# A change to a kernel

A Trainium2 kernel in raw Bass. Each change is traced through the code before it is run; then its result is given, and at the end why.

## The inputs

From the reference program:

~~~python
D_MODEL = 1024
BATCH = 1
SEQ = 256
DEPTH = 2
PLE_DIM = 256
N_NORMS = 6
EPS = 1e-6
D_RNN = 1024
N_RNN_BLOCKS = 16
RNN_BLOCK = D_RNN // N_RNN_BLOCKS
CONV_WIDTH = 4
LRU_C = 8.0
N_DIFF_HEADS = 8
DIFF_HEAD_DIM = 64
DIFF_V_DIM = 2 * DIFF_HEAD_DIM
D_QK = N_DIFF_HEADS * 2 * DIFF_HEAD_DIM
D_ATTN = N_DIFF_HEADS * DIFF_V_DIM
ROPE_THETA = 10000.0
Q_BLOCK = 128
D_FF = 3584
N_EXPERTS = 8
TOP_K = 2
N_DENSE_LAYERS = (DEPTH + 1) // 2
N_MOE_LAYERS = DEPTH // 2
D_IN = 2 * D_RNN + 2 * D_QK + D_ATTN + 2 * D_MODEL
SPLIT_POINTS = (D_RNN, 2 * D_RNN, 2 * D_RNN + D_QK, 2 * D_RNN + 2 * D_QK,
                2 * D_RNN + 2 * D_QK + D_ATTN, 2 * D_RNN + 2 * D_QK + D_ATTN + D_MODEL)
kernel_name = 'hybrid_rglru_diffattn_moe_block'
~~~

The reference program's inputs, by name, type and shape:

~~~text
x: float32 [1, 256, 1024]
p: float32 [2, 1, 256, 256]
positions: int32 [1, 256]
norm_g: float32 [2, 6, 1024]
w_in: float32 [2, 1024, 7168]
conv_w: float32 [2, 4, 1024]
conv_b: float32 [2, 1024]
lru_wa: float32 [2, 16, 64, 64]
lru_ba: float32 [2, 1024]
lru_wx: float32 [2, 16, 64, 64]
lru_bx: float32 [2, 1024]
lru_lam: float32 [2, 1024]
diff_lambda: float32 [2, 4, 64]
subln_g: float32 [2, 128]
w_proj_a: float32 [2, 1024, 1024]
w_proj_b: float32 [2, 1024, 1024]
w_out: float32 [2, 1024, 1024]
ffn_w_gate: float32 [1, 1024, 3584]
ffn_w_up: float32 [1, 1024, 3584]
ffn_w_down: float32 [1, 3584, 1024]
router_w: float32 [1, 1024, 8]
moe_w_gate: float32 [1, 8, 1024, 3584]
moe_w_up: float32 [1, 8, 1024, 3584]
moe_w_down: float32 [1, 8, 3584, 1024]
ple_w_proj: float32 [2, 256, 1024]
ple_w_gate: float32 [2, 1024, 1024]
~~~

## The kernel

This version passes the check below. Parts that the changes do not touch are left out, as marked.

~~~python
import math
from contextlib import ExitStack
import numpy as np
import concourse.bass as bass
from concourse import mybir
ALU = mybir.AluOpType
ACT = mybir.ActivationFunctionType
AX = mybir.AxisListType
F32 = mybir.dt.float32
F32R = mybir.dt.float32r
I32 = mybir.dt.int32
P = 128
D = 1024
SEQ = 256
DEPTH = 2
KT = D // P
BLK = SEQ // P
PLE = 256
PKT = PLE // P
N_NORMS = 6
EPS = 1e-6
HEADS = 8
HD = 64
D_FF = 3584
FT = D_FF // P
EXPERTS = 8
NEG = -1e30
TOKENS = P
MAX_EXTRA = 3
MAX_JOBS = EXPERTS + MAX_EXTRA
CH = 2048
RAW = 6
HC = CH // 2
SPL = 3
MIX = 40
GU = 28
FFN = 42
# ... lines 38 to 40 left out
BASE = (0, GATE0 + 4)
PLEP1 = BASE[1] + MIX
MOE0 = PLEP1 + 1
GROUP = (1, 2, 3, 4, 0, 5, 6)
N_LD0, N_LD1, N_LD2 = 2, 7, 3
U7 = 9
SCATTER = (1, 4, 8, 12)
TURN_W = 16
GATHER = (31, 33, 35, 37)
assert FFN % RAW == 0 and FFN % SPL == 0
def bass_hybrid_rglru_diffattn_moe(nc, x, p, positions, norm_g, w_in, conv_w, conv_b, lru_wa, lru_ba, lru_wx,
# ... lines 52 to 55 left out
    with ctx:
        base0 = 16512
        cursor = [base0]
        def at(name, off, shape, dt=F32):
            return nc.alloc_sbuf_tensor_at(name, shape, dt, offset=off)
        def keep(name, shape, dt=F32):
            off = cursor[0]
            size = 4 * int(np.prod(shape[1:]))
            cursor[0] = off + (size + 31) // 32 * 32
            return at(name, off, shape, dt)
# ... lines 66 to 68 left out
        X = keep("X", [P, BLK, D])
        PF = keep("PF", [P, DEPTH, PKT, SEQ])
        IDENT = keep("IDENT", [P, P])
        SWAP = keep("SWAP", [P, P])
        ONES = keep("ONES", [P, P])
        BEFORE = keep("BEFORE", [P, P])
        IOTA = keep("IOTA", [P, P])
        MASK = keep("MASK", [P, SEQ])
        COS = keep("COS", [P, SEQ])
        SIN = keep("SIN", [P, SEQ])
        V1 = keep("V1", [P, 98])
        V2 = keep("V2", [P, P])
        SPLAM = keep("SPLAM", [P, DEPTH * KT])
        GSUB = keep("GSUB", [P, DEPTH])
        NLAM = keep("NLAM", [P, DEPTH])
        EPSC = keep("EPSC", [P, 1])
        RW = keep("RW", [P, KT, EXPERTS])
        SQJ = keep("SQJ", [P, 512])
        RINV = keep("RINV", [P, SEQ])
        STAT = keep("STAT", [P, 24])
        JUNK = keep("JUNK", [P, 1])
        SM = keep("SM", [P, 144])
        RT = keep("RT", [P, 14, BLK, EXPERTS])
        AMX = keep("AMX", [P, 2, 4])
        ASUM = keep("ASUM", [P, 2, 4])
        AR = keep("AR", [P, 2, 4])
        JR = keep("JR", [P, BLK, MAX_JOBS + 1])
        JC = keep("JC", [P, BLK, MAX_JOBS + 1])
        JINFO = keep("JINFO", [P, 4], I32)
        arena = cursor[0]
        KB = 1024
        end = 229344
        a0 = arena
        HH = at("HH", a0, [P, KT, SEQ], F32R)
        HL = at("HL", a0 + 8 * KB, [P, KT, SEQ], F32R)
        o_rin = a0 + 16 * KB
        RIN = at("RIN", o_rin, [P, KT, SEQ + 3])
        o_bd = o_rin + 8 * KB + 128
        BD = at("BD", o_bd, [P, 2, KT, P])
        YAH = at("YAH", o_rin, [P, KT, SEQ], F32R)
        YAL = at("YAL", o_bd, [P, KT, SEQ], F32R)
        o_rt = o_bd + 8 * KB
        T2 = at("T2", o_rt, [P, KT, SEQ])
        IG = at("IG", o_rt + 8 * KB, [P, KT, SEQ])
        SC = at("SC", o_bd, [P, 2, 3 * SEQ])
        WT = at("WT", o_rt, [P, 2, 3 * P])
        OSQ = at("OSQ", o_rt + 8 * KB, [P, 2, SEQ])
        o_gel = o_rt + 16 * KB
        GEL = at("GEL", o_gel, [P, KT, SEQ])
        SGB = at("SGB", o_gel, [P, KT, SEQ])
        U = at("U", o_gel, [P, KT, SEQ])
        SQ = at("SQ", o_gel, [P, KT, SEQ])
        o_q = o_gel + 8 * KB
        Q = at("Q", o_q, [P, KT, SEQ])
        K = at("K", o_q + 8 * KB, [P, KT, SEQ])
        V = at("V", o_q + 16 * KB, [P, BLK, D])
        o_sga = o_q + 24 * KB
        SGA = at("SGA", o_sga, [P, KT, SEQ])
        QT = at("QT", o_sga, [P, 2, 2, SEQ])
        QS = at("QS", o_sga + 4 * KB, [P, 2, SEQ])
        COSR = at("COSR", o_sga + 6 * KB, [P, SEQ])
        SINR = at("SINR", o_sga + 7 * KB, [P, SEQ])
        top = o_sga + 8 * KB
        assert top <= end, (top, end)
        OALL, MSALL = Q, K
        YBH, YBL = HH, HL
        FH = at("FH", a0 + 16 * KB, [P, FT, SEQ], F32R)
        FL = at("FL", a0 + 44 * KB, [P, FT, SEQ], F32R)
        FS = at("FS", a0 + 72 * KB, [P, 2, 512])
        FA = at("FA", a0 + 76 * KB, [P, 2, 512])
        PP = (at("PP0", o_sga, [P, BLK, D]), at("PP1", o_q + 16 * KB, [P, BLK, D]))
        PHI = at("PHI", o_rt + 12 * KB, [P, PKT, SEQ], F32R)
        PLO = at("PLO", o_rt + 14 * KB, [P, PKT, SEQ], F32R)
        GROW = (at("GROW0", o_q, [P, D]), at("GROW1", a0 + 72 * KB, [P, D]), at("GROW2", o_q + 8 * KB, [P, D]),
                at("GROW3", o_q, [P, D]), at("GROW4", o_q + 12 * KB, [P, D]), at("GROW5", o_q + 8 * KB, [P, D]))
        ZG = (at("ZG0", o_q + 4 * KB, [P, D]), at("ZG1", a0 + 76 * KB, [P, D]), at("ZG2", o_q + 12 * KB, [P, D]),
              at("ZG3", o_q + 4 * KB, [P, D]), at("ZG4", a0 + 52 * KB, [P, D]), at("ZG5", o_q + 12 * KB, [P, D]))
        Z = (at("Z0", o_q, [P, BLK, D]), at("Z1", a0 + 16 * KB, [P, BLK, D]))
        HF = at("HF", o_rt, [P, KT, SEQ])
        HROW = at("HROW", o_rt + 8 * KB, [P, D])
        HTOK = at("HTOK", o_gel, [P, BLK, D])
        HTH = at("HTH", a0, [P, BLK, D], F32R)
        HTL = at("HTL", a0 + 8 * KB, [P, BLK, D], F32R)
        XGH = at("XGH", a0 + 16 * KB, [P, KT, TOKENS], F32R)
        XGL = at("XGL", a0 + 20 * KB, [P, KT, TOKENS], F32R)
        ATH = at("ATH", a0 + 24 * KB, [P, FT, TOKENS], F32R)
        ATL = at("ATL", a0 + 38 * KB, [P, FT, TOKENS], F32R)
        o_m = a0 + 52 * KB
        FACC = at("FACC", o_q, [P, BLK, D])
        o_m = o_sga
        MS = at("MS", a0 + 52 * KB, [P, 2, 512])
        DSEL = at("DSEL", o_m, [P, BLK, TOKENS], F32R)
        DC = at("DC", o_m + 1 * KB, [P, BLK, TOKENS])
        S = at("S", o_m + 2 * KB, [P, SEQ])
        JT = at("JT", o_m + 3 * KB, [P, 2 + 2 * BLK, MAX_EXTRA, EXPERTS])
        MA = at("MA", o_q + 8 * KB, [P, 2, 512])
        Y = at("Y", o_m + 4 * KB, [P, D])
        assert a0 + 56 * KB <= o_q
        PT = at("PT", o_rt, [P, DEPTH * BLK, PLE])
        R1 = at("R1", o_rt + 4 * KB, [98, P])
        R2 = at("R2", o_rt + 5 * KB, [P, P])
        DL = at("DL", o_rt + 6 * KB, [P, DEPTH * 4, HD])
        POSI = at("POSI", o_gel, [P, SEQ], I32)
        POSF = at("POSF", o_gel + KB, [P, SEQ])
        TT = at("TT", o_gel + 2 * KB, [P, 4, SEQ])
        IFR = at("IFR", o_gel + 6 * KB, [P, 1])
        def ssz(b, h):
            return STAT[:, 2 * b + h:2 * b + h + 1]
        def ssx(b, h):
            return STAT[:, 4 + 2 * b + h:5 + 2 * b + h]
        def stat(i, b):
            return STAT[:, 8 + 2 * i + b:9 + 2 * i + b]
        BZ, DZ, RZ, BX, DX, RC = range(6)
        B = [ctx.enter_context(nc.psum_tensor(f"bank{i}", [P, 512], F32)) for i in range(8)]
        def sem(name):
            return ctx.enter_context(nc.semaphore(name))
# ... lines 185 to 265 left out
        s_pl = sem("s_pl")
        s_pp = sem("s_pp")
        s_pz = sem("s_pz")
        s_pg = sem("s_pg")
# ... lines 270 to 291 left out
        def eva(layer, c):
            return 12 * layer + c - 3
        def evd(layer, c):
            return 24 * layer + (c + 1 if c < 4 else c - 11)
        def by_scalar(c):
            return 4 <= c < 16
        def rows(w):
            return w.rearrange("(k p) n -> p k n", p=P)
        def half(h):
            return slice(512 * h, 512 * h + 512)
        def order(n, b, h):
            return 2 * b + h + 1 if n in (1, 4) else 2 * h + b + 1
        def zcount(n, b, h):
            return 4 * n + order(n, b, h)
        def xcount(n, b, h):
            return 4 * n + 2 * b + h + 1
        def pcount(n, b, h):
            return {2: 0, 4: 4, 5: 8}[n] + order(n, b, h)
        def hcount(m, b, h):
            return 4 * (m if m < 4 else m - 1) + (2 * h + b + 1 if m == 0 else 2 * b + h + 1)
        def tcount(m, b, h):
            return 4 * m + (2 * h + b + 1 if m == 0 else 2 * b + h + 1)
        block = ctx.enter_context(nc.Block())
        Z_BANK = ((4, 5), (6, 7))
        PP_BANK = ((0, 4), (1, 5))
        T_BANK = (((4, 6), (5, 7)), ((2, 3), (2, 3)), ((2, 3), (2, 3)), ((6, 7), (6, 7)), ((2, 3), (2, 3)),
                  ((6, 7), (6, 7)))
        G_BANK = (7, 2, 3, 7)
        @block.sync
        def _(sp):
            def load(b, jobs, src, k):
                if isinstance(jobs, int) and b + FFN * jobs < RAW:
                    pass
                else:
                    sp.wait_ge(s_lo, 2 * (b - RAW + 1) + 2 * FFN * jobs)
                sp.dma_start(raw[b % RAW][:, :].rearrange("p (k n) -> p k n", k=k), src).then_inc(s_w[b % RAW], 16)
            def mixer(layer):
                b = BASE[layer]
                wi = rows(w_in[layer])
                for c in range(28):
                    if layer == 0 and c == 1:
                        sp.wait_ge(s_ld1, 16 * N_LD1)
                    if layer == 0 and c == 2:
                        sp.dma_start(DL[:, :, :],
                                     diff_lambda.rearrange("l j d -> (l j) d").partition_broadcast(P)).then_inc(s_ld2, 16)
                        sp.dma_start(PT[:, :, :], p.rearrange("l b (k t) d -> t (l b k) d", t=P)).then_inc(s_ld2, 16)
                        sp.dma_start(RW[:, :, :], rows(router_w[0])).then_inc(s_ld2, 16)
                    col = GROUP[c // 4] * D + (c % 4) * 256
                    load(b + c, 0, wi[:, :, col:col + 256], 8)
                for n, w in enumerate((w_proj_a, w_proj_b)):
                    for c in range(4):
                        load(b + 28 + 4 * n + c, 0, rows(w[layer])[:, :, 256 * c:256 * c + 256], 8)
                quarters(b + 36, 0, w_out[layer])
            def quarters(b, jobs, w):
                for c in range(4):
                    kk = 4 * (c % 2)
                    load(b + c, jobs, rows(w)[:, kk:kk + 4, half(c // 2)], 4)
            def embed(b, layer):
                load(b, 0, rows(ple_w_proj[layer]), 2)
            def expert(jobs, e):
                wg, wu, wd = (w[0, bass.ds(e, 1)].rearrange("a (k p) n -> p (a k) n", p=P)
                              for w in (moe_w_gate, moe_w_up, moe_w_down))
                for f in range(7):
                    for n, w in enumerate((wg, wu)):
                        for h in range(2):
                            load(MOE0 + 4 * f + 2 * n + h, jobs, w[:, 4 * h:4 * h + 4, 512 * f:512 * f + 512], 4)
                for d in range(14):
                    load(MOE0 + GU + d, jobs, wd[:, 2 * d:2 * d + 2, :], 2)
# ... lines 360 to 396 left out
        def _(pool):
            pool.memset(IDENT[:, :], 0.0).then_inc(s_pool, 1)
            pool.memset(SWAP[:, :], 0.0).then_inc(s_pool, 1)
            pool.memset(ONES[:, :], 1.0).then_inc(s_pool, 1)
            pool.memset(BEFORE[:, :], 1.0).then_inc(s_pool, 1)
            pool.memset(MASK[:, :], 0.0).then_inc(s_pool, 1)
# ... lines 403 to 421 left out
            def gates(layer):
                for kind, w in enumerate((lru_wa, lru_wx)):
                    pairs = w[layer].rearrange("(t h) c d -> h c t d", h=2)
                    for h in range(2):
                        pool.dma_start(BD[HD * h:HD * h + HD, kind, :, HD * h:HD * h + HD], pairs[h]).then_inc(s_bd, 16)
            pool.wait_ge(s_bdz, 1)
            gates(0)
            def gain_row(dst, layer, n, s):
                pool.dma_start(dst[:, :], norm_g[layer, n:n + 1].partition_broadcast(P)[:, 0, :]).then_inc(s, 16)
# ... lines 431 to 452 left out
        def _(act):
            chain = [0]
            def link(ins):
                chain[0] += 1
                ins.then_inc(s_ac, 1)
                act.wait_ge(s_ac, chain[0])
            for s, n in ((m_s, 2), (m_y0, 1)):
                act.sem_inc(s, n)
            def load(dst, src, s):
                act.dma_start(dst, src).then_inc(s, 16)
# ... lines 463 to 471 left out
            def hi(b, jobs=0):
                act.wait_ge(s_w[b % RAW], 16 * (b // RAW + 1) + 16 * (FFN // RAW) * jobs)
                for e in range(2):
                    if not (isinstance(jobs, int) and b + FFN * jobs < SPL):
                        act.wait_ge(s_pe, 2 * (b - SPL) + e + 1 + 2 * FFN * jobs)
                    r = slice(HC * e, HC * e + HC)
                    nc.scalar.activation(whi[b % SPL][:, r], raw[b % RAW][:, r], ACT.Copy).then_inc(s_hi, 1)
            def gcol(layer, n, t):
                i = (layer * N_NORMS + n) * KT + t
                return V1[:, i:i + 1]
            squared = []
            def square(src, sums, s):
                if squared:
                    act.wait_ge(*squared[-1])
                nc.scalar.activation(SQJ[:, :], src, ACT.Square, accum_out=sums).then_inc(s, 1)
                squared.append((s, sum(1 for done, _ in squared if done is s) + 1))
# ... lines 488 to 503 left out
            def root_z(n, b):
                act.wait_ge(s_zb, 2 * n + b + 1)
                act.wait_ge(s_zq, zcount(n, b, 1))
                nc.scalar.activation(stat(DZ, b), ssz(b, 1), ACT.Sqrt, bias=stat(BZ, b),
                                     scale=1.0 / D).then_inc(s_zs, 1)
            def square_x(m, b):
                for h in range(2):
                    if m:
                        act.wait_ge(s_xn, xcount(m - 1, b, h))
                    else:
                        act.wait_ge(s_ldx[b], 16)
                    square(X[:, b, half(h)], ssx(b, h), s_xq)
            def root_x(m, b):
                act.wait_ge(s_xb, 2 * m + b + 1)
                act.wait_ge(s_xq, 4 * m + 2 * b + 2)
                nc.scalar.activation(stat(DX, b), ssx(b, 1), ACT.Sqrt, bias=stat(BX, b),
                                     scale=1.0 / D).then_inc(s_xs, 1)
            def gained(m, b, h, dst, s):
                layer, n = m // 3, 2 * (m % 3)
                act.wait_ge(s_tp, tcount(m, b, h))
                bank = B[T_BANK[m][b][h]]
                for i in range(4):
                    t = 4 * h + i
                    ins = nc.scalar.activation(dst[:, t, P * b:P * b + P], bank[:, P * i:P * i + P], ACT.Copy,
                                               scale=gcol(layer, n, t))
                ins.then_inc(s, 1)
            def high(m, b, h):
                gained(m, b, h, HH, s_hh)
# ... lines 532 to 537 left out
            nc.scalar.activation(SIN[:, :], TT[:, 0, :], ACT.Sin).then_inc(s_r1, 1)
            nc.scalar.activation(COS[:, :], TT[:, 1, :], ACT.Sin).then_inc(s_r1, 1)
            act.wait_ge(s_tq, 1)
            nc.scalar.activation(V1[:, :], B[3][:, 0:98], ACT.Copy).then_inc(s_tc, 1)
# ... lines 542 to 548 left out
            def constants():
                act.wait_ge(s_c0, 1)
                nc.scalar.activation(SM[:, 0:16], SM[:, 16:32], ACT.Exp).then_inc(s_c1, 1)
                nc.scalar.activation(SM[:, 64:68], SM[:, 68:72], ACT.Exp).then_inc(s_c1, 1)
                for n in range(2):
                    act.wait_ge(s_tq, 2 + n)
                    nc.scalar.activation(PF[:, n, :, :], B[4 + n][:, :].rearrange("p (t s) -> p t s", t=2),
                                         ACT.Copy).then_inc(s_tc, 1)
            tables = [0]
            def table(f):
                if tables[0]:
                    act.wait_ge(s_tb, tables[0])
                tables[0] += 1
                nc.scalar.activation(JUNK[:, :], EPSC[:, :], f).then_inc(s_tb, 1)
            def pair(t, i):
                return t[:, 2 * i:2 * i + 2, :]
            def bank2(n):
                return B[n][:, :].rearrange("p (t s) -> p t s", t=2)
            def gate_functions(layer, j):
                for t in (2 * j, 2 * j + 1):
                    act.wait_ge(s_gt, KT * layer + t + 1)
                    bank = B[3 if t % 2 == 0 else 7]
                    col = layer * KT + t
                    link(nc.scalar.activation(T2[:, t, :], bank[:, 0:SEQ], ACT.Sigmoid, bias=V2[:, 80 + col:81 + col]))
                    nc.scalar.activation(IG[:, t, :], bank[:, SEQ:], ACT.Sigmoid, bias=V2[:, 96 + col:97 + col])
                    if layer == 0 and t == 0:
                        act.wait_ge(s_c2, 1)
                    ins = nc.scalar.activation(T2[:, t, :], T2[:, t, :], ACT.Tanh, scale=SPLAM[:, col:col + 1])
                    ins.then_inc(s_ga, 1)
# ... lines 578 to 670 left out
            def split_p(layer):
                nc.scalar.activation(PHI[:, :, :], PF[:, layer, :, :], ACT.Copy).then_inc(s_ph, 1)
            def embed(layer, b, h):
                if (b, h) == (1, 1):
                    act.wait_ge(s_pe, 2 * ((PP0, PLEP1)[layer] + 1))
                else:
                    act.wait_ge(s_pz, 3 * layer + 2 * b + h + 1)
                nc.scalar.activation(PP[layer][:, b, half(h)], B[PP_BANK[b][h]][:, :], ACT.Copy).then_inc(s_pp, 1)
            def gate(layer, jobs, b, h):
                n = 3 * layer + 2
                if b == 0:
                    act.wait_ge(s_z, (10 if layer else 6) + h)
                else:
                    act.wait_ge(s_pe, 2 * ((MOE0 if layer else GATE0) + 2 * h + 2) + 2 * FFN * jobs)
                act.wait_ge(s_rc, 2 * n + b + 1)
                nc.scalar.activation(Z[layer][:, b, half(h)], B[PP_BANK[b][h]][:, :], ACT.Sigmoid,
                                     scale=stat(RC, b)).then_inc(s_pg, 1)
# ... lines 688 to 868 left out
        def _(dve):
            chain = [0]
            def mark(ins):
                chain[0] += 1
                ins.then_inc(s_dc, 1)
                return chain[0]
            def link(ins):
                dve.wait_ge(s_dc, mark(ins))
            v = nc.vector
            def pair(t, i):
                return t[:, 2 * i:2 * i + 2, :]
            def bank2(n):
                return B[n][:, :].rearrange("p (t s) -> p t s", t=2)
            def lo(b, jobs=0):
                for e in range(2):
                    lo_half(b, e, jobs)
            def lo_half(b, e, jobs=0):
                dve.wait_ge(s_hi, 2 * b + e + 1 + 2 * FFN * jobs)
                r = slice(HC * e, HC * e + HC)
                v.tensor_tensor(wlo[b % SPL][:, r], raw[b % RAW][:, r], whi[b % SPL][:, r].bitcast(F32),
                                ALU.subtract).then_inc(s_lo, 1)
            for s, n in ((f_g, 2), (f_a, 2), (m_a, 2), (m_tl, 1), (m_y1, 1)):
                dve.sem_inc(s, n)
            def gcol(layer, n, t):
                i = (layer * N_NORMS + n) * KT + t
                return V1[:, i:i + 1]
            def rest(m, b, h):
                layer, n = m // 3, 2 * (m % 3)
                dve.wait_ge(s_hh, hcount(m, b, h))
                bank = B[T_BANK[m][b][h]]
                for i in range(4):
                    t = 4 * h + i
                    ins = v.scalar_tensor_tensor(out=HL[:, t, P * b:P * b + P], in0=bank[:, P * i:P * i + P],
                                                 scalar=gcol(layer, n, t), in1=HH[:, t, P * b:P * b + P].bitcast(F32),
                                                 op0=ALU.mult, op1=ALU.subtract)
                ins.then_inc(s_hl, 1)
            def bias_z(n, b):
                dve.wait_ge(s_zq, zcount(n, b, 0))
                v.tensor_scalar(stat(BZ, b), ssz(b, 0), 1.0 / D, EPS, ALU.mult, ALU.add).then_inc(s_zb, 1)
            def bias_x(m, b):
                dve.wait_ge(s_xq, 4 * m + 2 * b + 1)
                v.tensor_scalar(stat(BX, b), ssx(b, 0), 1.0 / D, EPS, ALU.mult, ALU.add).then_inc(s_xb, 1)
            def inverse_x(m, b):
                dve.wait_ge(s_xs, 2 * m + b + 1)
                v.reciprocal(stat(RC, b), stat(DX, b)).then_inc(s_rc, 1)
            def inverse_row(i, bank):
                dve.wait_ge(s_rt, i)
                link(v.tensor_copy(RINV[:, :], B[bank][:, 0:SEQ]))
            last_g = [0, 0]
            def gain_z(n, b, h):
                if n in (0, 1, 3):
                    dve.wait_ge(s_zq, zcount(n, b, h))
                    src = B[Z_BANK[b][h]][:, :]
                else:
                    dve.wait_ge(s_zp, pcount(n, b, h))
                    src = (FACC if n == 4 else Z[n // 3])[:, b, half(h)]
                dve.wait_ge(s_g, 16 * (n + 1))
                if b == 1:
                    dve.wait_ge(s_xn, xcount(n, 0, h))
                last_g[h] = mark(v.tensor_tensor(ZG[n][:, half(h)], src, GROW[n][:, half(h)], ALU.mult))
            def add_z(n, b):
                dve.wait_ge(s_zs, 2 * n + b + 1)
                link(v.reciprocal(stat(RZ, b), stat(DZ, b)))
                for h in range(2):
                    dve.wait_ge(s_dc, last_g[h])
                    v.scalar_tensor_tensor(out=X[:, b, half(h)], in0=ZG[n][:, half(h)], scalar=stat(RZ, b),
                                           in1=X[:, b, half(h)], op0=ALU.mult, op1=ALU.add).then_inc(s_xn, 1)
            def scaled(dst, src):
                return v.tensor_tensor(dst, src, RINV[:, :].unsqueeze(1).to_broadcast([P, 2, SEQ]), ALU.mult)
# ... lines 938 to 956 left out
            def input_gates(layer):
                dve.wait_ge(s_ga, KT * (layer + 1))
                v.tensor_tensor(IG[:, :, :], IG[:, :, :], U[:, :, :], ALU.mult).then_inc(s_iu, 1)
            def recurrence_input(layer, i):
                if i == 0:
                    dve.wait_ge(s_den, layer + 1)
                    dve.wait_ge(s_sq, layer + 1)
                    dve.wait_ge(s_iu, layer + 1)
                link(v.reciprocal(T2[:, i, :], T2[:, i, :]))
                link(v.scalar_tensor_tensor(out=SQ[:, i, :], in0=SQ[:, i, :], scalar=2.0, in1=T2[:, i, :],
                                            op0=ALU.mult, op1=ALU.mult))
                v.tensor_tensor(IG[:, i, :], IG[:, i, :], SQ[:, i, :], ALU.mult).then_inc(s_bl, 1)
            def scan(layer, g):
                dve.wait_ge(s_bl, KT * layer + 4 * g + 4)
                dve.wait_ge(s_al, 2 * layer + g + 1)
                for i in range(4 * g, 4 * g + 4):
                    ins = v.tensor_tensor_scan(RIN[:, i, 3:], T2[:, i, :], IG[:, i, :], 0.0, ALU.mult, ALU.add)
                link(ins)
            def tables_scaled(layer):
                if layer == 0:
                    dve.wait_ge(s_r1, 2)
                v.tensor_tensor(COSR[:, :], COS[:, :], RINV[:, :], ALU.mult)
                link(v.tensor_tensor(SINR[:, :], SIN[:, :], RINV[:, :], ALU.mult))
            def rotate(layer, i):
                n = 8 * layer + i
                dst = pair(Q, i) if i < 4 else pair(K, i - 4)
                cos, sin = (t[:, :].unsqueeze(1).to_broadcast([P, 2, SEQ]) for t in (COSR, SINR))
                dve.wait_ge(s_qs, n + 1)
                v.tensor_tensor(QS[:, :, :], bank2(6), sin, ALU.mult)
                link(v.tensor_tensor(dst, QT[:, i % 2, :, :], cos, ALU.mult))
                v.tensor_tensor(dst, dst, QS[:, :, :], ALU.add).then_inc(s_qr, 1)
# ... lines 988 to 1014 left out
            def normalise_heads(layer, g):
                ms, o = (t[:, 4 * g:4 * g + 4, :] for t in (MSALL, OALL))
                dve.wait_ge(s_os, 2 * layer + g + 1)
                v.scalar_tensor_tensor(out=o, in0=o, scalar=GSUB[:, layer:layer + 1], in1=ms, op0=ALU.mult,
                                       op1=ALU.mult).then_inc(s_yf, 1)
            def split_heads(layer, g):
                dve.wait_ge(s_ybh, 2 * layer + g + 1)
                r = lambda t: t[:, 4 * g:4 * g + 4, :]
                v.tensor_tensor(r(YBL), r(OALL), r(YBH).bitcast(F32), ALU.subtract).then_inc(s_yb, 1)
# ... lines 1024 to 1112 left out
            def split_p(layer):
                dve.wait_ge(s_ph, layer + 1)
                v.tensor_tensor(PLO[:, :, :], PF[:, layer, :, :], PHI[:, :, :].bitcast(F32),
                                ALU.subtract).then_inc(s_pl, 1)
            def embedded(layer, b, h):
                i = 4 * layer + order(2, b, h)
                dve.wait_ge(s_pp, 4 * layer + 4)
                dve.wait_ge(s_pg, i)
                z = Z[layer][:, b, half(h)]
                v.tensor_tensor(z, z, PP[layer][:, b, half(h)], ALU.mult).then_inc(s_zp, 1)
# ... lines 1123 to 1269 left out
            def tokens(b):
                for h in range(2):
                    v.scalar_tensor_tensor(out=HTOK[:, b, half(h)], in0=X[:, b, half(h)], scalar=stat(RC, b),
                                           in1=HROW[:, half(h)], op0=ALU.mult, op1=ALU.mult).then_inc(r_ht, 1)
# ... lines 1274 to 1279 left out
            def rt(n):
                return RT[:, n, :, :]
            def rt1(n):
                return RT[:, n, :, 0:1]
            def wide(n):
                return RT[:, n, :, 0:1].to_broadcast([P, BLK, EXPERTS])
# ... lines 1286 to 1302 left out
            def tokens_rest(n):
                dve.wait_ge(r_th, n + 1)
                r = (slice(None), n // 2, half(n % 2))
                v.tensor_tensor(HTL[r[0], r[1], r[2]], HTOK[r[0], r[1], r[2]], HTH[r[0], r[1], r[2]].bitcast(F32),
                                ALU.subtract).then_inc(r_tl, 1)
# ... lines 1308 to 1313 left out
            def selection(col, sem_):
                for b in range(BLK):
                    ins = v.tensor_scalar(DSEL[:, b, :], IOTA[:, :], JR[:, b, col], None, ALU.is_equal)
                ins.then_inc(sem_, 1)
# ... lines 1318 to 1333 left out
            def each(row):
                return row.unsqueeze(1).to_broadcast(shape)
# ... lines 1336 to 1397 left out
            def combined(i):
                dve.wait_ge(m_p7, 4 + U7 * jobs + i + 1)
                f = FACC[:, i // 2, half(i % 2)]
                v.tensor_tensor(f, f, B[i][:, :], ALU.add).then_inc(s_zp, 1)
# ... lines 1402 to 1435 left out
        def _(pe):
            mm = nc.tensor.matmul
            def three(dst, w, x, sl_w, sl_x, weights_stay, start, stop):
                wh, wl = w[0][sl_w], w[1][sl_w]
                xh, xl = x[0][sl_x], x[1][sl_x]
                terms = ((wh, xh), (wh, xl), (wl, xh)) if weights_stay else ((xh, wh), (xh, wl), (xl, wh))
                for n, (a, b) in enumerate(terms):
                    ins = mm(dst, a, b, start=start and n == 0, stop=stop and n == 2, skip_group_check=True)
                return ins
            A = slice(None)
            def wslot(b):
                return whi[b % SPL], wlo[b % SPL]
            def split(b, e, jobs=0, turns=0):
                pe.wait_ge(s_lo, 2 * b + e + 1 + 2 * FFN * jobs + 24 * turns)
            def chunk8(b, x, bank, ready=None, jobs=0, turns=0):
                for k in range(KT):
                    if k % 4 == 0:
                        split(b, k // 4, jobs, turns)
                    if ready:
                        ready(k)
                    for t in range(2):
                        ins = three(B[bank][:, SEQ * t:SEQ * t + SEQ], wslot(b), x,
                                    (A, slice(256 * k + P * t, 256 * k + P * t + P)), (A, k, A), True,
                                    k == 0 and t == 0, k == KT - 1)
                    if k % 4 == 3:
                        ins.then_inc(s_pe, 1)
            def chunk8_first(b, m, bank, jobs=0):
                out = [B[bank][:, SEQ * t:SEQ * t + SEQ] for t in range(2)]
                for k in range(KT):
                    if k % 4 == 0:
                        split(b, k // 4, jobs)
                    if k % 4 == 0:
                        pe.wait_ge(s_hh, hcount(m, 1, k // 4))
                    for t in range(2):
                        cols = slice(256 * k + P * t, 256 * k + P * t + P)
                        mm(out[t], whi[b % SPL][:, cols], HH[:, k, :], start=k == 0 and t == 0, stop=False,
                           skip_group_check=True)
                        mm(out[t], wlo[b % SPL][:, cols], HH[:, k, :], start=False, stop=False, skip_group_check=True)
                for k in range(KT):
                    if k % 4 == 0:
                        pe.wait_ge(s_hl, hcount(m, 1, k // 4))
                    for t in range(2):
                        cols = slice(256 * k + P * t, 256 * k + P * t + P)
                        ins = mm(out[t], whi[b % SPL][:, cols], HL[:, k, :], start=False, stop=k == KT - 1,
                                 skip_group_check=True)
                    if k % 4 == 3:
                        ins.then_inc(s_pe, 1)
            def chunk8v(b, x, bank):
                for k in range(KT):
                    if k % 4 == 0:
                        split(b, k // 4)
                    for t in range(BLK):
                        ins = three(B[bank][:, 256 * t:256 * t + 256], wslot(b), x,
                                    (A, slice(256 * k, 256 * k + 256)), (A, k, slice(P * t, P * t + P)), False,
                                    k == 0 and t == 0, k == KT - 1)
                    if k % 4 == 3:
                        ins.then_inc(s_pe, 1)
            def tokens8(b, x, blk, k0, bank, release, ready=None, jobs=0, middle=None):
                for k in range(4):
                    if k % 2 == 0:
                        split(b, k // 2, jobs)
                    if ready:
                        ready(k0 + k)
                    ins = three(B[bank][:, :], wslot(b), x, (A, half(k)), (A, k0 + k, slice(P * blk, P * blk + P)),
                                False, k0 + k == 0, k0 + k == KT - 1)
                    if release and k % 2 == 1:
                        ins.then_inc(s_pe, 1)
                    if middle and k == 1:
                        middle()
                return ins
            def tokens8_first(b, m, blk, h, bank, release, jobs, middle=None):
                x = slice(P * blk, P * blk + P)
                pe.wait_ge(s_hh, hcount(m, blk, h))
                for k in range(4):
                    if k % 2 == 0:
                        split(b, k // 2, jobs)
                    mm(B[bank][:, :], HH[:, 4 * h + k, x], whi[b % SPL][:, half(k)], start=k + h == 0, stop=False,
                       skip_group_check=True)
                    mm(B[bank][:, :], HH[:, 4 * h + k, x], wlo[b % SPL][:, half(k)], start=False, stop=False,
                       skip_group_check=True)
                    if middle and k == 1:
                        middle()
                pe.wait_ge(s_hl, hcount(m, blk, h))
                for k in range(4):
                    ins = mm(B[bank][:, :], HL[:, 4 * h + k, x], whi[b % SPL][:, half(k)], start=False,
                             stop=h == 1 and k == 3, skip_group_check=True)
                    if release and k % 2 == 1:
                        ins.then_inc(s_pe, 1)
                return ins
            def turn_x(m, b, h, free=None):
                if m:
                    pe.wait_ge(s_xn, xcount(m - 1, b, h))
                else:
                    pe.wait_ge(s_ldx[b], 16)
                if m in (1, 2, 3, 5) and b == 1:
                    pe.wait_ge(s_hl, hcount(m, 0, h))
                if m == 4 and b == 1:
                    pe.wait_ge(s_hf, h + 1)
                for i in range(4):
                    t = 4 * h + i
                    ins = nc.tensor.transpose(B[T_BANK[m][b][h]][:, P * i:P * i + P], X[:, b, P * t:P * t + P],
                                              IDENT[:, :])
                ins.then_inc(s_tp, 1)
            def inverse_row(m, bank):
                pe.wait_ge(s_rc, 2 * m + 2)
                for b in range(BLK):
                    ins = nc.tensor.transpose(B[bank][:, P * b:P * b + P], stat(RC, b).to_broadcast([P, P]),
                                              IDENT[:, :])
                ins.then_inc(s_rt, 1)
            pe.wait_ge(s_pool, 15)
            for h in range(2):
                for b in range(BLK):
                    turn_x(0, b, h)
            pe.wait_ge(s_ld1, 16 * N_LD1)
            nc.tensor.transpose(B[3][:, 0:98], R1[:, :], IDENT[0:98, 0:98])
            nc.tensor.transpose(B[3][:, 128:256], R2[:, :], IDENT[:, :]).then_inc(s_tq, 1)
            def turn_p():
                pe.wait_ge(s_ld2, 16 * N_LD2)
                for layer in range(DEPTH):
                    for k in range(PKT):
                        for b in range(BLK):
                            ins = nc.tensor.transpose(B[4 + layer][:, SEQ * k + P * b:SEQ * k + P * b + P],
                                                      PT[:, BLK * layer + b, P * k:P * k + P], IDENT[:, :])
                    ins.then_inc(s_tq, 1)
            def gate_products(layer, t):
                n = KT * layer + t
                if t % 2 == 0:
                    pe.wait_ge(s_u, 4 * layer + t // 2 + 1)
                if t == 0:
                    pe.wait_ge(s_bd, 64 * (layer + 1))
                if t >= 2:
                    pe.wait_ge(s_ga, n - 1)
                bank = B[3 if t % 2 == 0 else 7]
                for kind in range(2):
                    ins = mm(bank[:, SEQ * kind:SEQ * kind + SEQ], BD[:, kind, t, :], U[:, t, :],
                             start=True, stop=True)
                ins.then_inc(s_gt, 1)
            def swap(layer, i):
                n = 8 * layer + i
                pe.wait_ge(s_eva, eva(layer, 4 + i))
                if i:
                    pe.wait_ge(s_qr, n)
                mm(B[6][:, :], SWAP[:, :], QT[:, i % 2, :, :], start=True, stop=True).then_inc(s_qs, 1)
            def scores(layer, h):
                n = HEADS * layer + h
                if h == 0:
                    pe.wait_ge(s_qr, 8 * layer + 8)
                else:
                    pe.wait_ge(s_mx, n)
                for m in range(2):
                    r = slice(HD * m, HD * m + HD)
                    mm(B[4 + m][:, 0:P], Q[r, h, 0:P], K[r, h, 0:P], start=True, stop=True)
                for m in range(2):
                    r = slice(HD * m, HD * m + HD)
                    ins = mm(B[4 + m][:, P:P + SEQ], Q[r, h, P:SEQ], K[r, h, :], start=True, stop=True)
                ins.then_inc(s_sc, 1)
            def turn(layer, h):
                n = HEADS * layer + h
                pe.wait_ge(s_df, n + 1)
                if h:
                    pe.wait_ge(s_wc, n)
                sc = SC[:, h % 2, :]
                for i, c in enumerate((0, SEQ, SEQ + P)):
                    ins = nc.tensor.transpose(B[6][:, P * i:P * i + P], sc[:, c:c + P], IDENT[:, :])
                ins.then_inc(s_wt, 1)
            def values(layer, h):
                n = HEADS * layer + h
                pe.wait_ge(s_wc, n + 1)
                if h:
                    pe.wait_ge(s_oc, n)
                else:
                    pe.wait_ge(s_eva, eva(layer, 15))
                c = slice(P * h, P * h + P)
                mm(B[7][:, 0:SEQ], V[:, 0, c], WT[:, h % 2, 0:SEQ], start=True, stop=False, skip_group_check=True)
                mm(B[7][:, P:SEQ], V[:, 1, c], WT[:, h % 2, SEQ:SEQ + P], start=False, stop=True,
                   skip_group_check=True).then_inc(s_o, 1)
            def head_square(layer, h):
                n = HEADS * layer + h
                pe.wait_ge(s_oc, n + 1)
                if h:
                    pe.wait_ge(s_oe, n)
                mm(B[3][:, 0:SEQ], ONES[:, :], OSQ[:, h % 2, :], start=True, stop=True).then_inc(s_om, 1)
            def mixer(layer):
                b = BASE[layer]
                for c in range(MIX - 4):
                    if c >= 3:
                        if by_scalar(c - 3):
                            pe.wait_ge(s_eva, eva(layer, c - 3))
                        else:
                            pe.wait_ge(s_evd, evd(layer, c - 3))
                    bank = c % 3
                    if 12 <= c < 16:
                        chunk8v(b + c, (HH, HL), bank)
                    elif c < 28:
                        if c == 1:
                            chunk8(b + c, (HH, HL), bank, lambda k: inverse_row(3 * layer, 3) if k == 4 else None)
                        elif c:
                            chunk8(b + c, (HH, HL), bank)
                        else:
                            chunk8_first(b, 3 * layer, bank)
                    elif c < 32:
                        if c == 28:
                            pe.wait_ge(s_ya, layer + 1)
                        chunk8(b + c, (YAH, YAL), bank)
                    else:
                        ready = lambda k: pe.wait_ge(s_yb, 2 * layer + k // 4 + 1) if k % 4 == 0 else None
                        chunk8(b + c, (YBH, YBL), bank, ready if c == 32 else None)
                    if c == 1 and layer == 0:
                        turn_p()
                    if 2 <= c < 6:
                        gate_products(layer, 2 * (c - 2))
                        gate_products(layer, 2 * (c - 2) + 1)
                    if 5 <= c < 13:
                        swap(layer, c - 5)
                    if 14 <= c < 22:
                        scores(layer, c - 14)
                    if 16 <= c < 24:
                        turn(layer, c - 16)
                    if 17 <= c < 25:
                        values(layer, c - 17)
                    if 18 <= c < 26:
                        head_square(layer, c - 18)
            def merge_out(layer):
                b, m, y = BASE[layer] + 36, 3 * layer + 1, (YAH, YAL)
                ready = lambda k: pe.wait_ge(s_ml, 4 * layer + k // 2 + 1) if k % 2 == 0 else None
                tokens8(b, y, 0, 0, Z_BANK[0][0], False, ready)
                tokens8(b + 1, y, 0, 4, Z_BANK[0][0], False, ready).then_inc(s_z, 1)
                tokens8(b, y, 1, 0, Z_BANK[1][0], True)
                tokens8(b + 1, y, 1, 4, Z_BANK[1][0], True)
                tokens8(b + 2, y, 0, 0, Z_BANK[0][1], False)
                tokens8(b + 3, y, 0, 4, Z_BANK[0][1], False).then_inc(s_z, 1)
                tokens8(b + 2, y, 1, 0, Z_BANK[1][1], True)
                turn_x(m, 0, 0)
                tokens8(b + 3, y, 1, 4, Z_BANK[1][1], True, middle=lambda: turn_x(m, 0, 1))
            def embed(layer):
                b = (PP0, PLEP1)[layer]
                pe.wait_ge(s_pl, layer + 1)
                for blk in range(BLK):
                    for h in range(2):
                        last = (blk, h) == (1, 1)
                        for k in range(PKT):
                            split(b, k)
                            ins = three(B[PP_BANK[blk][h]][:, :], wslot(b), (PHI, PLO),
                                        (A, slice(D * k + 512 * h, D * k + 512 * h + 512)),
                                        (A, k, slice(P * blk, P * blk + P)), False, k == 0, k == PKT - 1)
                            if last:
                                ins.then_inc(s_pe, 1)
                        if not last:
                            ins.then_inc(s_pz, 1)
                        if (blk, h) == (0, 1):
                            turn_x(3 * layer + 1, 1, 0)
                        if (blk, h) == (1, 0):
                            turn_x(3 * layer + 1, 1, 1)
            def embed_gates(b, jobs, layer):
                m = 3 * layer + 2
                tokens8_first(b, m, 0, 0, PP_BANK[0][0], False, jobs)
                tokens8_first(b + 1, m, 0, 1, PP_BANK[0][0], False, jobs, lambda: turn_x(m, 1, 0)).then_inc(s_z, 1)
                turn_x(m, 1, 1)
                tokens8_first(b, m, 1, 0, PP_BANK[1][0], True, jobs)
                tokens8_first(b + 1, m, 1, 1, PP_BANK[1][0], True, jobs)
                tokens8(b + 2, (HH, HL), 0, 0, PP_BANK[0][1], False, None, jobs)
                tokens8(b + 3, (HH, HL), 0, 4, PP_BANK[0][1], False, None, jobs).then_inc(s_z, 1)
                tokens8(b + 2, (HH, HL), 1, 0, PP_BANK[1][1], True, None, jobs)
                tokens8(b + 3, (HH, HL), 1, 4, PP_BANK[1][1], True, None, jobs,
                        None if layer else lambda: turn_x(3, 0, 0))
            mixer(0)
            merge_out(0)
            embed(0)
            def dense(s, b, it):
                q = (b - FFN0) // 2 % 2
                for n in range(2):
                    pe.wait_ge(f_a if n else f_g, s + 1)
                    first = isinstance(s, int) and s == 0 and n == 0
                    if first:
                        pe.wait_ge(s_pp, 1)
                        chunk8_first(b, 1, 0)
                    elif isinstance(s, int) and s == 0:
                        pe.wait_ge(s_pp, 2)
                        chunk8(b + n, (HH, HL), 1, lambda k: inverse_row(1, 6) if k == 4 else None)
                    else:
                        chunk8(b + n, (HH, HL), 2 * q + n, None, 0, it)
            for s in range(2):
                dense(s, FFN0 + 2 * s, 0)
            with pe.Fori(0, 2) as it:
                for q in range(2, 8):
                    dense(6 * it + q, FFN0 + 2 * q, it)
            def down(d, k, blk, h):
                b = FFN0 + GU + d
                split(b, k)
                return three(B[Z_BANK[blk][h]][:, :], wslot(b), (FH, FL),
                             (A, slice(D * k + 512 * h, D * k + 512 * h + 512)),
                             (A, 2 * d + k, slice(P * blk, P * blk + P)), False, d == 0 and k == 0, d == 13 and k == 1)
            pe.wait_ge(s_pp, 4)
            for d in range(12):
                pe.wait_ge(f_l, d + 1)
                for k in range(2):
                    for blk in range(BLK):
                        for h in range(2):
                            ins = down(d, k, blk, h)
                    ins.then_inc(s_pe, 1)
            pe.wait_ge(f_l, 14)
            for blk in range(BLK):
                for h in range(2):
                    for d in (12, 13):
                        for k in range(2):
                            ins = down(d, k, blk, h)
                            if (blk, h) == (1, 1):
                                ins.then_inc(s_pe, 1)
                    if (blk, h) != (1, 1):
                        ins.then_inc(s_z, 1)
                    if (blk, h) == (1, 0):
                        turn_x(2, 0, 0)
                        turn_x(2, 0, 1)
            embed_gates(GATE0, 0, 0)
            turn_x(3, 0, 1)
            turn_x(3, 1, 0)
            turn_x(3, 1, 1)
            mixer(1)
            merge_out(1)
            embed(1)
            for b in range(BLK):
                for k in range(KT):
                    if k % 4 == 0:
                        pe.wait_ge(s_hf, 2 * b + k // 4 + 1)
                    ins = mm(B[6][:, EXPERTS * b:EXPERTS * b + EXPERTS], HF[:, k, P * b:P * b + P], RW[:, k, :],
                             start=k == 0 and b == 0, stop=k == KT - 1, skip_group_check=True)
            ins.then_inc(r_lg, 1)
            def ranks():
                pe.wait_ge(r_sel, 1)
                sel = (RT[:, 9, 0, :], RT[:, 9, 1, :])
                mm(B[6][:, 0:8], BEFORE[:, :], sel[0], start=True, stop=True)
                mm(B[6][:, 8:16], ONES[:, :], sel[0], start=True, stop=False)
                mm(B[6][:, 8:16], BEFORE[:, :], sel[1], start=False, stop=True)
                mm(B[6][:, 16:24], ONES[:, :], sel[0], start=True, stop=False)
                mm(B[6][:, 16:24], ONES[:, :], sel[1], start=False, stop=True).then_inc(r_rk, 1)
            ranks()
            def gather(u, bank=7):
                src = HTH if u < 2 else HTL
                for i in range(4):
                    t = 4 * (u % 2) + i
                    for b in range(BLK):
                        ins = mm(B[bank][:, P * i:P * i + P], src[:, b, P * t:P * t + P], DSEL[:, b, :],
                                 start=b == 0, stop=b == BLK - 1)
                ins.then_inc(m_p7, 1)
            def scatter(i, bank):
                mm(B[bank][:, :], S[:, P * (i // 2):P * (i // 2) + P], Y[:, half(i % 2)], start=True,
                   stop=True).then_inc(m_p7, 1)
            pe.wait_ge(m_d, 1)
            for u in range(4):
                if u == 0:
                    pe.wait_ge(r_th, 4)
                if u == 1:
                    pe.wait_ge(r_tl, 4)
                if u == 3:
                    pe.wait_ge(m_b7, 3)
                gather(u, G_BANK[u])
            pe.wait_ge(s_pp, 8)
            pe.wait_ge(m_z, 3)
            pe.wait_ge(r_j, 1)
            jobs = pe.value_load(JINFO[0:1, 0:1], min_val=EXPERTS, max_val=MAX_JOBS)
            with pe.Fori(0, jobs) as j:
                for c in range(FFN):
                    b = MOE0 + c
                    if c == 0:
                        pe.wait_ge(m_b7, 4 + U7 * j)
                    if c < GU:
                        f, part = c // 4, c % 4
                        bank = 2 * (f % 2) + part // 2
                        if part % 2 == 0:
                            pe.wait_ge(m_a if part else m_s, 7 * j + (f + 1 if f else 2))
                        for k in range(4):
                            kt = 4 * (part % 2) + k
                            if k % 2 == 0:
                                split(b, k // 2, j)
                            ins = three(B[bank][:, :], wslot(b), (XGH, XGL), (A, slice(512 * k, 512 * k + 512)),
                                        (A, kt, A), False, kt == 0, kt == KT - 1)
                            if k % 2 == 1:
                                ins.then_inc(s_pe, 1)
                    else:
                        d = c - GU
                        if d == 0:
                            pe.wait_ge(m_y0, j + 1)
                            pe.wait_ge(m_y1, j + 1)
                        if d % 2 == 0:
                            pe.wait_ge(m_tl, 7 * j + 2 + d // 2)
                        for k in range(2):
                            split(b, k, j)
                            for h in range(2):
                                ins = three(B[4 + h][:, :], wslot(b), (ATH, ATL),
                                            (A, slice(D * k + 512 * h, D * k + 512 * h + 512)), (A, 2 * d + k, A),
                                            False, d == 0 and k == 0, d == 13 and k == 1)
                            ins.then_inc(s_pe, 1)
                    if c in SCATTER:
                        i = SCATTER.index(c)
                        if i == 0:
                            pe.wait_ge(m_y0, j + 1)
                            pe.wait_ge(m_y1, j + 1)
                        pe.wait_ge(m_b7, 4 + U7 * j + i)
                        scatter(i, 7)
                    if c % 4 == 1 and 5 <= c < 30:
                        f = (c - 5) // 4
                        pe.wait_ge(m_a, 7 * j + f + 3)
                        pe.wait_ge(m_tl, 7 * j + f + 1)
                        for i in range(4):
                            ins = nc.tensor.transpose(B[6][:, P * i:P * i + P], MA[:, f % 2, P * i:P * i + P],
                                                      IDENT[:, :])
                        ins.then_inc(m_t, 1)
                    if c == TURN_W:
                        pe.wait_ge(m_dc, j + 1)
                        pe.wait_ge(m_b7, 4 + U7 * j + 4)
                        for t in range(BLK):
                            ins = nc.tensor.transpose(B[7][:, P * t:P * t + P], DC[:, t, :], IDENT[:, :])
                        ins.then_inc(m_p7, 1)
                    if c in GATHER:
                        u = GATHER.index(c)
                        pe.wait_ge(m_d, j + 2)
                        pe.wait_ge(m_b7, 4 + U7 * j + 5 + u)
                        gather(u)
            pe.wait_ge(m_y0, jobs + 1)
            pe.wait_ge(m_y1, jobs + 1)
            pe.wait_ge(m_b7, 4 + U7 * jobs)
            for i in range(4):
                scatter(i, i)
            turn_x(5, 0, 0)
            turn_x(5, 0, 1)
            embed_gates(MOE0, jobs, 1)
_INS = ['x', 'p', 'positions', 'norm_g', 'w_in', 'conv_w', 'conv_b', 'lru_wa', 'lru_ba', 'lru_wx', 'lru_bx', 'lru_lam',
        'diff_lambda', 'subln_g', 'w_proj_a', 'w_proj_b', 'w_out', 'ffn_w_gate', 'ffn_w_up', 'ffn_w_down', 'router_w',
        'moe_w_gate', 'moe_w_up', 'moe_w_down', 'ple_w_proj', 'ple_w_gate']
def kernel(**inputs):
    import numpy as _np
    import concourse.bacc as _bacc
    from concourse import mybir as _mybir
    from concourse.bass_utils import run_bass_kernel_spmd as _run
    nc = _bacc.Bacc("TRN2", target_bir_lowering=False, num_devices=1)
    given = {name: _np.ascontiguousarray(inputs[name]) for name in _INS}
    freq = 10000.0 ** (-_np.arange(0, HD, 2, dtype=_np.float64) / HD)
    given['inv_freq'] = _np.tile(freq.astype(_np.float32), 4).reshape(P, 1)
    arrays, args = {}, []
    for name, a in given.items():
        arrays[f"in_{name}_dram"] = a
        args.append(nc.dram_tensor(f"in_{name}_dram", a.shape, _mybir.dt.from_np(a.dtype), kind="ExternalInput").ap())
    args.append(nc.dram_tensor("out_0_dram", (1, SEQ, D), F32, kind="ExternalOutput").ap())
    bass_hybrid_rglru_diffattn_moe(nc, *args)
    r = _run(nc, [arrays], core_ids=[0])
    return r.results[0]["out_0_dram"]
~~~

## The check

Each version is built for the chip and then run in the instruction-level simulator with its race detector on. The run must end, and the outputs must be finite and agree with the reference within bounds. A version can fail by a data race, a semaphore race, a deadlock, NaN or inf, wrong values, a read of memory that it has not written, or a refusal by the build. The simulator fills memory that was never written with NaN and refuses most reads of bytes that still belong to an earlier tile.

## Change 1, to the kernel above

~~~diff
--- before.py
+++ after.py
@@ -1536,6 +1536,9 @@
                     ins = nc.tensor.transpose(B[T_BANK[m][b][h]][:, P * i:P * i + P], X[:, b, P * t:P * t + P],
                                               IDENT[:, :])
                 ins.then_inc(s_tp, 1)
+            def idle_work(bank, n):
+                for _ in range(n):
+                    mm(B[bank][:, 0:SEQ], ONES[:, :], COS[:, :], start=True, stop=True)
             def inverse_row(m, bank):
                 pe.wait_ge(s_rc, 2 * m + 2)
                 for b in range(BLK):
@@ -1748,6 +1751,7 @@
                         turn_x(2, 0, 1)
             embed_gates(GATE0, 0, 0)
             turn_x(3, 0, 1)
+            idle_work(2, 8)
             turn_x(3, 1, 0)
             turn_x(3, 1, 1)
             mixer(1)
@@ -1768,7 +1772,9 @@
                 mm(B[6][:, 8:16], BEFORE[:, :], sel[1], start=False, stop=True)
                 mm(B[6][:, 16:24], ONES[:, :], sel[0], start=True, stop=False)
                 mm(B[6][:, 16:24], ONES[:, :], sel[1], start=False, stop=True).then_inc(r_rk, 1)
+            idle_work(7, 5)
             ranks()
+            idle_work(7, 3)
             def gather(u, bank=7):
                 src = HTH if u < 2 else HTL
                 for i in range(4):
@@ -1786,6 +1792,10 @@
                     pe.wait_ge(r_th, 4)
                 if u == 1:
                     pe.wait_ge(r_tl, 4)
+                if u == 2:
+                    idle_work(6, 2)
+                if u == 3:
+                    idle_work(6, 2)
                 if u == 3:
                     pe.wait_ge(m_b7, 3)
                 gather(u, G_BANK[u])
@@ -1856,8 +1866,10 @@
             pe.wait_ge(m_b7, 4 + U7 * jobs)
             for i in range(4):
                 scatter(i, i)
+            idle_work(7, 7)
             turn_x(5, 0, 0)
             turn_x(5, 0, 1)
+            idle_work(5, 2)
             embed_gates(MOE0, jobs, 1)
 _INS = ['x', 'p', 'positions', 'norm_g', 'w_in', 'conv_w', 'conv_b', 'lru_wa', 'lru_ba', 'lru_wx', 'lru_bx', 'lru_lam',
         'diff_lambda', 'subln_g', 'w_proj_a', 'w_proj_b', 'w_out', 'ffn_w_gate', 'ffn_w_up', 'ffn_w_down', 'router_w',
~~~

### Trace

1. Inventory of the hunks.
- Hunk 1 adds `idle_work(bank, n)`: n fp32 matmuls into `B[bank][:, 0:SEQ]`, reading `ONES` and `COS`, with no wait and no increment.
- Hunk 2: `idle_work(2, 8)` between `turn_x(3, 0, 1)` and `turn_x(3, 1, 0)`.
- Hunk 3: bank 7, five before `ranks()` and three after.
- Hunk 4: bank 6, two before each of gathers u=2 and u=3.
- Hunk 5: bank 7, seven after the final scatters; bank 5, two before `embed_gates(MOE0, jobs, 1)`.

2. Operands. The output is [128, 256] fp32, 1 KiB, inside one 2 KiB bank. The stationary operand is [128,128] and the moving one [128,256], both fp32 in SBUF, a shape pairing `head_square` already uses. `ONES` comes from the pool memset, and PE passed `pe.wait_ge(s_pool, 15)`. `COS` is written by ACT's Sin with `s_r1`. The first idle call follows all of layer 0, where `scores` waits `s_qr` from `rotate`, whose `COSR` comes from `COS` after `dve.wait_ge(s_r1, 2)`. Both are `keep` tensors with their own bytes, so nothing overlays them.

3. Hunk 2, bank 2. Could an evacuation of bank 2 still be running? Its last writer is `turn_x(2, 1, 0)`, since `T_BANK[2][1][0]` is 2. Readers are ACT `high` and DVE `rest`. `tokens8_first(b, m, 1, 0, ...)` waits `s_hl >= hcount(2,1,0)` = 8+3 = 11, and `rest` itself waits for `s_hh`. Both reads are complete before the idle work. The next user is `mixer(1)` c=2, also on PE, starting with `start` at k=0, t=0. The PSUM page of the Trainium skill says matmuls start and complete in program order, so the junk is overwritten in order, and the starting matmul clears the whole bank's bits.

4. Hunk 3, bank 7. The last group there is `Z_BANK[1][1]` in `merge_out(1)`, read by `gain_z(3,1,1)` and by the squaring of z. `embed(1)` runs `turn_x(4, 1, 1)`, which waits `s_xn >= xcount(3,1,1)` = 16. That increment comes from `add_z(3, 1)`, which waits `last_g[1]` and `s_zs`; `root_z` waits `s_zq >= zcount(3,1,1)`. The body of `square_z` is left out, but that count covers its last increment. Both readers are finished. `PP_BANK` is 0, 4, 1, 5; logits and ranks use bank 6; `T_BANK[4]` uses 2 and 3. The next bank 7 writer is `gather(0, 7)` with `start=b == 0`, on PE after the three.

5. Hunk 4, bank 6. Do the idle matmuls destroy rank counts still needed? `ranks()` leaves 24 columns and raises `r_rk`. Before the gather loop PE waits `m_d >= 1`, raised by DVE's `selection`, which compares `IOTA` with `JR`, built from those ranks. At u=1 PE also waits `r_tl >= 4`, from `tokens_rest` on DVE. The exact lines that evacuate bank 6 are left out, so a later read of the totals for `JINFO` cannot be excluded from print alone. The printed dataflow makes selection downstream of ranks and expert totals, which place the job offsets; DVE is a strict FIFO. The next write is the job loop's transpose at c=5, a full overwrite of 512 columns by PE. There `m_a >= 3` and `m_tl >= 1` guard it on trip 0, and later trips are untouched.

6. Hunk 5, bank 7. Per job `m_p7` rises 4 scatters + 1 turn + 4 gathers = 9 = `U7`. `pe.wait_ge(m_b7, 4 + U7 * jobs)` thus covers the last gather, for 8 jobs at 76 and for 11 at 103. The final `scatter(i, i)` uses banks 0–3 only, whose readers `combined` are undisturbed. `turn_x(5, 0, 1)` then overwrites all 512 columns of bank 7.

7. Hunk 5, bank 5. The job loop accumulates into `B[4 + h]`; reuse from one trip to the next is guarded by `m_y0` and `m_y1` at j+1. PE waits both at `jobs + 1` before the scatters, so the last trip's bank 5 is drained. The embed result was drained at `s_pp >= 8`. `turn_x(5, ...)` writes banks 6 and 7. `embed_gates` later opens bank 5 with `start` at `k0 + k == 0`.

8. Groups, counts, progress. Each idle matmul has `start=True, stop=True`; at every insertion point the bank's prior group has closed. In `ranks()` the multi-part groups sit in bank 6 while idle work is in bank 7 outside the function. No semaphore is raised, so no count shifts and no wait is added.

9. Weighing. The riskiest new access is the bank 6 write before gather u=2, closed by `pe.wait_ge(m_d, 1)` as far as printed lines go. Every other bank has an explicit drain ahead of it. The forecast is a pass, with remaining doubt on the hidden evacuation of the ranks.

Verdict before the run: it passes the check (chance of passing: 88 in 100).

### Result

The version failed with a data race.

~~~text
PsumBankConflict: PSUM bank conflict (core 0): DVE READ(bank6) and the earlier PE WRITE(bank6) both use PSUM bank 6, partitions 0-31, and nothing orders them: the earlier instruction is PE instruction #5841 and engine DVE is only synchronized with PE instructions through #5810.
Prior Instruction I-12000 :  PE Matmult out=[dt.float32@bank6_set:[[512, 128], [1, 256]]] in=[dt.float32@COS_69_set:[[256, 128], [1, 256]], dt.float32@ONES_65_set:[[128, 128], [1, 128]]] start_tensor_calc=True stop_tensor_calc=True tile_size=(128, 128) tile_position=(0, 0) 
Current Instruction I-5342 : DVE TensorScalarPtr out=[dt.float32@RT_83_set+192:[[224, 128], [1, 8]]] in=[dt.float32@bank6_set+16:[[512, 128], [1, 8]], 128] op0=AluOpType.is_gt reverse0=False op1=AluOpType.bypass reverse1=False apply_transpose=False is_tensor_scalar_addr=False is_scalar_tensor_tensor=False is_tensor_tensor_scan=False negate_second_output=False 
~~~

## Trying a fix

The message sets a DVE is_gt against 128, reading eight columns of bank 6 from offset 16, against an earlier PE matmul on `COS` and `ONES`. DVE is ordered only through PE #5810; the write is #5841. Columns 16:24 are the totals from `ranks()`. The only bank 6 fillers are the two `idle_work(6, 2)` lines. `m_d` at 1 and `r_tl` at 4 therefore do not cover this read; DVE likely makes it after the first selection, for the extra jobs. A repair can use a bank already drained there. Each gather's own bank, `G_BANK[u]`, is free immediately before that gather: bank 3 at u=2, and bank 7 at u=3 after `m_b7` reaches 3. Waiting on `r_j` instead could deadlock, as its left-out producer may follow gather evacuations.

~~~diff
--- before.py
+++ after.py
@@ -1793,10 +1793,8 @@
                 if u == 1:
                     pe.wait_ge(r_tl, 4)
-                if u == 2:
-                    idle_work(6, 2)
-                if u == 3:
-                    idle_work(6, 2)
                 if u == 3:
                     pe.wait_ge(m_b7, 3)
+                if u >= 2:
+                    idle_work(G_BANK[u], 2)
                 gather(u, G_BANK[u])
             pe.wait_ge(s_pp, 8)
~~~

The fillers now write exactly where the following gather writes, with no wait between them, so any reader drained for the gather is drained for them. The gather's first `start=True` matmul of each column range overwrites the filler values. Bank 6 keeps its totals until the job loop, as in the passing kernel. No semaphore count changes. The remaining risk is a hidden reader at another filler bank; the printed waits cover banks 2, 5 and 7 there. Chance of passing: 93 in 100.

The patched version passed the check.

The run confirms that moving the fillers off bank 6 cures the fault without adding order; the patched version was not run on a chip. All the dummy matmuls stay. They write only columns 0:256 of the bank, while the gather writes all 512 columns, so the two write the same bank but not exactly the same place. Given up is the u=3 pair's place ahead of `pe.wait_ge(m_b7, 3)`: it can no longer fill that wait. All four could stand in bank 3 before `gather(2, 3)`. That the read serves the extra jobs, and what precedes `r_j`, are guesses at left-out lines.

## Why change 1 failed

The rule comes from the PSUM page of the Trainium skill: two engines on one bank and quadrant need ordering, at whichever columns they meet. In the passing kernel no PE write touched bank 6 between `ranks()` and the job loop, which stands behind `pe.wait_ge(r_j, 1)`. A chip could be harmed: overwritten totals, or a collision with wrong reads. Nothing excludes either order there.

The trace in hindsight. Step 5 asked the right question and closed it wrongly: "The printed dataflow makes selection downstream of ranks and expert totals". It assumed that `m_d` covers every reader of bank 6. A signal that follows the use of the ranks does not show that the totals have been read, and DVE's FIFO order orders no read issued after the increment.

The printed code gave the warning. `MAX_JOBS = EXPERTS + MAX_EXTRA` separates base jobs from extras, `JT` is sized by `MAX_EXTRA`, and PE waits `r_j` separately, after the gathers, before loading `JINFO`. That separate wait suggests that `m_d` does not stand for the finished job list.

Step 9 picked the u=2 write into bank 6 as the riskiest, left out the u=3 write, and again rested on `m_d`. Its claim that this wait closes the access is false for both calls. Step 5 also names `m_tl >= 1` as a guard of the transpose on trip 0, but DVE's `sem_inc` at its start already gives `m_tl` that 1, so this wait shows nothing about bank 6. The counts hold on recount: 11, 16, 76 and 103. The drains named for banks 2, 5 and 7 agree with the pass of the patched version, which keeps those calls.

To carry over. When dummy matmuls are added to a PSUM bank that holds several results, find for each column range its last reader and a wait that follows that read. A signal derived from one of the results does not by itself free the bank.
